# A change to a kernel

A Trainium2 kernel in Tile. Each change is traced through the code before it is run; then its result is given, and at the end why.

## The inputs

From the reference program:

~~~python
D_MODEL = 2048
BATCH = 1
SEQ = 256
DEPTH = 1
MEM_LEN = 256
N_BRANCH = 4
MIX_WIDTH = D_MODEL // 4
NSA_HEAD_DIM = 64
NSA_HEADS = MIX_WIDTH // NSA_HEAD_DIM
NSA_KV_GROUPS = 2
NSA_GQA = NSA_HEADS // NSA_KV_GROUPS
NSA_N_BRANCH = 3
NSA_CMP_LEN = 32
NSA_CMP_STRIDE = 16
NSA_SEL_BLOCK = 64
NSA_N_SEL = 16
NSA_WINDOW = 512
NSA_Q_BLOCK = 128
NSA_FORCE_SCORE = 1e6
HGRN_HEAD_DIM = 128
HGRN_HEADS = MIX_WIDTH // HGRN_HEAD_DIM
HGRN_CHUNK = 64
HGRN_F_MIN = 1e-6
POOL_WINDOWS = (2, 4, 8, 16)
POOL_GROUPS = 4
POOL_GROUP_DIM = MIX_WIDTH // POOL_GROUPS
SG_CHUNK = 128
SG_HEADS = 4
SG_HEAD_DIM = MIX_WIDTH // SG_HEADS
X_HEADS = 4
X_HEAD_DIM = 128
X_WIDTH = X_HEADS * X_HEAD_DIM
D_FF = 5632
CONV_WIDTH = 3
LN_EPS = 1e-5
NEG_INF = -1e30
DEEPNORM_ALPHA = (2 * DEPTH) ** 0.25
DEEPNORM_BETA = (8 * DEPTH) ** -0.25
W_IN_COLS = sum(IN_SPLITS)
kernel_name = 'hybrid_nsa_hgrn2_pool_sgu_deepnorm'
~~~

The reference program's inputs, by name, type and shape:

~~~text
x: float32 [1, 256, 2048]
mem: float32 [1, 256, 2048]
w_in: float32 [1, 2048, 13080]
nsa_cmp_pos: float32 [1, 2, 32, 64]
nsa_cmp_w: float32 [1, 2, 32, 64, 64]
hgrn_lb_logits: float32 [1, 512]
hgrn_norm_g: float32 [1, 512]
pool_w: float32 [1, 4, 128, 128]
pool_scale: float32 [1, 512]
sg_ln_g: float32 [1, 512]
sg_ln_b: float32 [1, 512]
sg_w: float32 [1, 4, 128, 128]
sg_b: float32 [1, 4, 128]
w_branch: float32 [1, 4, 512, 2048]
w_mix_out: float32 [1, 2048, 2048]
ln_mix_g: float32 [1, 2048]
ln_mix_b: float32 [1, 2048]
mem_ln_g: float32 [2048]
mem_ln_b: float32 [2048]
xattn_q: float32 [1, 2048, 512]
xattn_k: float32 [1, 2048, 512]
xattn_v: float32 [1, 2048, 512]
xattn_o: float32 [1, 512, 2048]
ln_x_g: float32 [1, 2048]
ln_x_b: float32 [1, 2048]
ffn_in: float32 [1, 2048, 11264]
ffn_conv_w: float32 [1, 3, 5632]
ffn_conv_b: float32 [1, 5632]
ffn_out: float32 [1, 5632, 2048]
ln_ffn_g: float32 [1, 2048]
ln_ffn_b: float32 [1, 2048]
~~~

## The kernel

This version passes the check below. Parts that the changes do not touch are left out, as marked.

~~~python
from contextlib import ExitStack
import numpy as np
import concourse.bass as bass
import concourse.tile as tile
from concourse import mybir
from concourse._compat import with_exitstack
F32 = mybir.dt.float32
F32R = mybir.dt.float32r
AF = mybir.ActivationFunctionType
ALU = mybir.AluOpType
AX = mybir.AxisListType
P = 128
T = 256
D = 2048
FF = 5632
EPS = 1e-5
ALPHA = 2.0 ** 0.25
NEG = -1e32
C_ID = 0
C_D0 = 128
C_D1 = 256
C_DC = 512
C_RM = 544
C_EPS = 545
C_MEMG = 546
C_MEMB = 562
C_MIXG = 578
C_MIXB = 594
C_LXG = 610
C_LXB = 626
C_PSC = 642
C_CW = 646
C_CB = 778
C_POS = 822
C_SEL = 886
C_END = 1014
LEVELS = (64, 32, 16, 8, 4, 2, 1)
CH_F, CH_Q, CH_I, CH_G = "hf", "hq", "hi", "hg"
@with_exitstack
def trunk_kernel(ctx: ExitStack, tc: tile.TileContext, A, out: bass.AP):
    nc = tc.nc
    ctx.enter_context(tc.manual_schedule())
    p_raw = ctx.enter_context(tc.tile_pool(name="raw", bufs=3))
    p_wh = ctx.enter_context(tc.tile_pool(name="wh", bufs=4))
    p_wl = ctx.enter_context(tc.tile_pool(name="wl", bufs=4))
    p_g = ctx.enter_context(tc.tile_pool(name="g", bufs=32))
    p_h = ctx.enter_context(tc.tile_pool(name="h", bufs=8))
    p_c = ctx.enter_context(tc.tile_pool(name="c", bufs=1))
    p_s = ctx.enter_context(tc.tile_pool(name="s", bufs=8))
    p_mm = ctx.enter_context(tc.tile_pool(name="mm", bufs=4, space=bass.MemoryType.PSUM))
    p_sd = ctx.enter_context(tc.tile_pool(name="sd", bufs=4, space=bass.MemoryType.PSUM))
    uid = [0]
    def nm(s):
        uid[0] += 1
        return f"{s}_{uid[0]}"
    def g_tile(shape, dt=F32, s="g"):
        return p_g.tile(shape, dt, tag="g", name=nm(s))
    def h_tile(shape, dt=F32, s="h"):
        return p_h.tile(shape, dt, tag="h", name=nm(s))
    def s_tile(n, s="s"):
        return p_s.tile([P, n], F32, tag=f"s{n}", name=nm(s))
    def mm_ps(s="mm"):
        return p_mm.tile([P, 512], F32, tag="mm", name=nm(s))
    def sd_ps(s="sd"):
        return p_sd.tile([P, 512], F32, tag="sd", name=nm(s))
    def rf(ap):
        return ap.bitcast(F32)
    V, S, G, PE = nc.vector, nc.scalar, nc.gpsimd, nc.tensor
    def split(h_out, l_out, src):
        S.copy(h_out, src)
        V.tensor_sub(l_out, src, rf(h_out))
    units = A["units"]
    st = {"dma": 0, "prep": 0}
    raws = {}
    preps = {}
    xraw = []
    XT = []
    def issue_x(k0, n):
        r = xraw[k0 // 4]
        nc.sync.dma_start(r[:, k0 % 4:k0 % 4 + n, :], A["xT"][:, k0:k0 + n, :])
    def issue_dma():
        u = st["dma"]
        if u >= len(units):
            return
        src, n = units[u]
        if u < 4:
            xraw.append(g_tile([P, 4, T], s="xtraw"))
        r = p_raw.tile([P, 4, n], F32, tag="raw", name=nm("raw"))
        rr = r.rearrange("p a n -> p (a n)")
        if u == 0:
            issue_x(0, 1)
            for q in range(4):
                nc.sync.dma_start(rr[:, q * n:(q + 1) * n], src[:, q * n:(q + 1) * n])
                if q < 3:
                    issue_x(q + 1, 1)
        else:
            if u < 4:
                issue_x(4 * u, 4)
            nc.sync.dma_start(rr, src)
        raws[u] = r
        st["dma"] += 1
    deep = 290
    spill = {i for i in range(8, deep) if i % 3 == 2}
    def prep_one():
        i = st["prep"]
        u, hh = divmod(i, 2)
        if u >= len(units):
            return
        while st["dma"] <= u:
            issue_dma()
        n = units[u][1]
        r = raws[u]
        if i in spill:
            wh, wl = g_tile([P, 2, n], F32R, s="wh"), g_tile([P, 2, n], F32R, s="wl")
        else:
            wh = p_wh.tile([P, 2, n], F32R, tag="wh", name=nm("wh"))
            wl = p_wl.tile([P, 2, n], F32R, tag="wl", name=nm("wl"))
        if i < 8:
            x2 = g_tile([P, 2, 2, T], F32R, s="xT")
            XT.append(x2)
            step_ = 1 if i < 2 else 2
            for q in range(0, 2, step_):
                split(x2[:, q:q + step_, 0, :], x2[:, q:q + step_, 1, :], xraw[u][:, 2 * hh + q:2 * hh + q + step_, :])
                split(wh[:, q:q + step_, :], wl[:, q:q + step_, :], r[:, 2 * hh + q:2 * hh + q + step_, :])
        else:
            split(wh, wl, r[:, 2 * hh:2 * hh + 2, :])
        preps[i] = (wh, wl)
        st["prep"] += 1
        if hh == 1:
            del raws[u]
            issue_dma()
    cur = [0]
    def next_half(ahead=None):
        i = cur[0]
        cur[0] += 1
        if ahead is None:
            ahead = 4 if 8 <= i < deep - 4 else 2
        prep_to(i + ahead)
        return preps.pop(i)
    def prep_to(i):
        while st["prep"] <= min(i, 2 * len(units) - 1):
            prep_one()
    active = []
    def step():
        for gen in list(active):
            try:
                next(gen)
            except StopIteration:
                active.remove(gen)
    def drain():
        while active:
            step()
    def tm_half(ps, X, hb, nk, w, t):
        wh, wl = w
        n = wh.shape[2]
        for j in range(2):
            first = hb == 0 and j == 0
            last = hb == nk // 2 - 1 and j == 1
            xh = X[hb][:, j, 0, t * P:(t + 1) * P]
            xl = X[hb][:, j, 1, t * P:(t + 1) * P]
            PE.matmul(ps[:, :n], xh, wh[:, j, :], start=first, stop=False)
            PE.matmul(ps[:, :n], xh, wl[:, j, :], start=False, stop=False)
            PE.matmul(ps[:, :n], xl, wh[:, j, :], start=False, stop=last)
    def skewed(parts, evac, ahead=0):
        base = cur[0]
        ws = []
        for t in range(2):
            for k, (ps, X, hb, nk, ev) in enumerate(parts):
                if t == 0:
                    ws.append(next_half(min(2, len(parts) - 1 - k) if not ahead else ahead))
                tm_half(ps[t], X, hb, nk, ws[k], t)
                if ev is not None:
                    evac(ps[t], ev, t)
                if t == 1 and not ahead:
                    prep_to(base + len(parts) + k)
                step()
    def chunk_tm(X, nk, evac):
        ps = [mm_ps(), mm_ps()]
        for hb in range(nk // 2):
            w = next_half()
            for t in range(2):
                tm_half(ps[t], X, hb, nk, w, t)
            if hb == nk // 2 - 1:
                evac(ps)
            step()
    def chunk_fm(X, nk, evac, alloc=None):
        ps = [(alloc or mm_ps)() for _ in range(4)]
        for hb in range(nk // 2):
            wh, wl = next_half()
            for c in range(4):
                for j in range(2):
                    first = hb == 0 and j == 0
                    last = hb == nk // 2 - 1 and j == 1
                    x2 = X[hb][:, j, :, :].rearrange("p a t -> p (a t)")
                    if first:
                        PE.matmul(ps[c], wh[:, j, c * P:(c + 1) * P], x2, start=True, stop=False)
                    PE.matmul(ps[c][:, :T], wl[:, j, c * P:(c + 1) * P], X[hb][:, j, 0, :], start=False, stop=False)
                    if not first:
                        PE.matmul(ps[c], wh[:, j, c * P:(c + 1) * P], x2, start=False, stop=last)
            if hb == nk // 2 - 1:
                evac(ps)
            step()
    def fm_sum(dst, ps, scale=1.0, shape=None):
        tmp = h_tile([P, T], s="fmt")
        S.activation(tmp, ps[:, T:], AF.Copy, scale=scale)
        src, t2 = ps[:, :T], tmp[:, :]
        if shape is not None:
            src, t2 = shape(src), shape(t2)
        V.scalar_tensor_tensor(dst, src, scale, t2, op0=ALU.mult, op1=ALU.add)
    cst = p_c.tile([P, C_END], F32, tag="cst", name="cst")
    ident = cst[:, C_ID:C_ID + P]
    eps = cst[:, C_EPS:C_EPS + 1]
    def consts():
        while st["dma"] < 4:
            yield
        nc.sync.dma_start(cst, A["cst"])
    def load(name, shape, s, pool=g_tile):
        t_ = pool(shape, s=s)
        G.dma_start(t_, A[name])
        return t_
    def load_row(name, n, s, pool=h_tile):
        t_ = pool([P, n], s=s)
        G.dma_start(t_, A[name].partition_broadcast(P))
        return t_
    BR = {}
    def br_alloc(n):
        BR[n] = [g_tile([P, 2, 2, T], F32R, s=f"br{n}") for _ in range(2)]
    done = set()
    hg = {}
    def hg_f(ps):
        fs = g_tile([P, 2, 512], s="hgf")
        for t in range(2):
            S.activation(fs[:, t, :], ps[t], AF.Sigmoid)
        hg["f"] = fs
    def hg_q(ps):
        hg["qk"] = [g_tile([P, 4, 2, P], s="qk") for _ in range(2)]
        for h in range(4):
            tmp = h_tile([P, T], s="fmt")
            S.copy(tmp, ps[h][:, T:])
            for t in range(2):
                V.tensor_add(hg["qk"][t][:, h, 1, :], ps[h][:, t * P:(t + 1) * P], tmp[:, t * P:(t + 1) * P])
        hg["q_ok"] = True
    def hg_i(ps):
        iv = g_tile([P, 2, 512], s="hgi")
        for t in range(2):
            S.copy(iv[:, t, :], ps[t])
        hg["i"] = iv
    def hg_g(ps):
        sg = g_tile([P, 2, 512], s="hgs")
        ng = load_row("norm_g", 512, "ng")
        for t in range(2):
            S.activation(sg[:, t, :], ps[t], AF.Silu)
            V.tensor_mul(sg[:, t, :], sg[:, t, :], ng)
        hg["sg"] = sg
    def hgrn():
        while st["dma"] < 5:
            yield
        lg = h_tile([P, 512], s="lg")
        nc.sync.dma_start(lg, A["lb_logits"].partition_broadcast(P))
        lbt = h_tile([P, 512], s="lb")
        oml = h_tile([P, 512], s="oml")
        hgm_raw = g_tile([P, 1024], s="hgmr")
        nc.sync.dma_start(hgm_raw, A["hgM"][:, 0:1024])
        hgm_raw2 = h_tile([P, 512], s="hgmr2")
        nc.sync.dma_start(hgm_raw2, A["hgM"][:, 640:1152])
        yield
        V.tensor_sub(lbt, lg, lg)
        S.activation(lbt, lbt, AF.Exp)
        yield
        V.reciprocal(oml, lbt)
        yield
        V.tensor_mul(lbt, lbt, oml)
        V.tensor_sub(lbt, lbt, lbt)
        V.tensor_scalar(oml, lbt, -1.0, 1.0, op0=ALU.mult, op1=ALU.add)
        hgm = g_tile([P, 1024], F32R, s="hgm")
        G.tensor_copy(hgm, hgm_raw)
        hgm2 = h_tile([P, 512], F32R, s="hgm2")
        G.tensor_copy(hgm2, hgm_raw2)
        hmask = load("hgmask", [P, 8, P], "hmask")
        yield
        while "f" not in hg:
            yield
        fs = hg["f"]
        lf = g_tile([P, 2, 512], s="lf")
        for t in range(2):
            f = fs[:, t, :]
            V.tensor_mul(f, f, oml)
            V.tensor_add(f, f, lbt)
            V.tensor_scalar(f, f, 1e-6, None, op0=ALU.max)
            S.activation(lf[:, t, :], f, AF.Ln)
            V.tensor_scalar(f, f, -1.0, 1.0, op0=ALU.mult, op1=ALU.add)
# ... lines 292 to 294 left out
        for t in range(2):
            split(lh[:, t, :], ll[:, t, :], lf[:, t, :])
            yield
        while "q_ok" not in hg:
            yield
        qk = hg["qk"]
# ... lines 301 to 306 left out
        at = {}
        xs = {}
        def stage_a(h, t):
            x = g_tile([P, 8, P], s="X")
            for q in range(2):
                pe = sd_ps()
                for k, w in enumerate((lh, ll)):
                    c0 = t * P + q * 512
                    lhsT = w[:, t, h * P:(h + 1) * P]
                    rhs = hgm[:, c0:c0 + 512] if c0 + 512 <= 1024 else hgm2
                    PE.matmul(pe, lhsT, rhs, start=k == 0, stop=k == 1)
                S.activation(x[:, 4 * q:4 * q + 4, :], pe.rearrange("p (l t) -> p l t", l=4), AF.Exp)
            b = qk[t][:, h, :, :]
            ci, l0 = (0, 1) if t == 0 else (7, 0)
            V.tensor_mul(x[:, ci, :], x[:, ci, :], b[:, t, :])
            for n, m in enumerate(LEVELS):
                v = bass.AP(tensor=b.tensor, offset=b.offset, ap=[list(b.ap[0]), [2 * m, P // (2 * m)], [P + m, 2], [1, m]])
                xv = x[:, l0 + n, :].rearrange("p (b two m) -> p b two m", two=2, m=m)
                V.tensor_tensor(xv, xv, v, op=ALU.mult)
            xs[h, t] = (x, ci, l0)
        def stage_b(h, t):
            x, ci, l0 = xs[h, t]
            pm = g_tile([P, 8, P], s="Pm")
            for q in range(2):
                pp = sd_ps()
                for r in range(4):
                    n = 4 * q + r
                    o = pp[:, r * P:(r + 1) * P]
                    if n < 7:
                        PE.matmul(o, x[:, l0 + n, :], x[:, l0 + n, :], start=True, stop=True)
                    else:
                        PE.matmul(o, qk[t][:, h, 0, :], qk[t][:, h, 1, :], start=True, stop=True)
                V.tensor_mul(pm[:, 4 * q:4 * q + 4, :], pp.rearrange("p (l t) -> p l t", l=4), hmask[:, 4 * q:4 * q + 4, :])
            a = h_tile([P, 3, P], s="At") if t == 0 else at[h]
            at[h] = a
            V.tensor_reduce(out=a[:, t, :], in_=pm.rearrange("p l t -> p t l"), axis=AX.X, op=ALU.add)
            if t == 1:
# ... lines 344 to 347 left out
                del xs[h, 0], xs[h, 1]
        ot = [None, None]
        while "i" not in hg or "sg" not in hg:
            yield
        iv, sg = hg["i"], hg["sg"]
        on = g_tile([P, 2, 512], s="hgo")
        hss = s_tile(8, "hss")
        def stage_c(h):
            a = at[h]
            po = sd_ps()
            hs = slice(h * P, (h + 1) * P)
            PE.matmul(po[:, :P], a[:, 0, :], iv[:, 0, hs], start=True, stop=True)
            PE.matmul(po[:, P:2 * P], a[:, 2, :], iv[:, 0, hs], start=True, stop=False)
            PE.matmul(po[:, P:2 * P], a[:, 1, :], iv[:, 1, hs], start=False, stop=True)
            S.copy(on[:, :, hs], po[:, :2 * P].rearrange("p (t c) -> p t c", t=2))
            sq = h_tile([P, 2, P], s="sq")
            for t in range(2):
                S.activation(sq[:, t, :], on[:, t, hs], AF.Square, accum_out=hss[:, 2 * h + t:2 * h + t + 1])
        its = [(h, t) for h in range(4) for t in range(2)]
        for n, (h, t) in enumerate(its):
            stage_a(h, t)
            yield
            stage_b(h, t)
            if n >= 3 and t == 1:
                stage_c(h - 1)
        yield
# ... lines 374 to 410 left out
    def ns_q(ps):
        qt = g_tile([P, 4, T], s="nq")
        for j in range(4):
            fm_sum(qt[:, j, :], ps[j], scale=0.125)
        ns["q"] = qt
    def ns_v(ps):
        vp = ns["vp"]
        gs = s_tile(48, "gs")
        for t in range(2):
            pv = ps[t][:, :T].rearrange("p (b g e) -> p b g e", b=2, g=2)
            for g in range(2):
                S.copy(vp[:, t, :, g, 64 * g:64 * g + 64], pv[:, :, g, :])
            S.activation(gs[:, 24 * t:24 * t + 24], ps[t][:, T:T + 24], AF.Sigmoid)
        gv = gs[:, 0:24].rearrange("p (j n g) -> p j n g", j=4, n=3)[:, :, 0, :]
        V.tensor_scalar(gv, gv, cst[:, C_RM:C_RM + 1], None, op0=ALU.mult)
        ns["gs"] = gs
    def nsa_pre():
        ns["kb"] = g_tile([P, 2, 2, T], s="kb")
        G.memset(ns["kb"], 0.0)
        yield
        ns["vp"] = g_tile([P, 2, 2, 2, P], s="vp")
        G.memset(ns["vp"], 0.0)
        ns["kcb"] = p_c.tile([P, 2, 16], F32, tag="kcb", name="kcb")
        G.memset(ns["kcb"], 0.0)
        yield
    def nsa():
        while "kc" not in ns:
            yield
        wts = []
# ... lines 440 to 443 left out
        tbs = []
        for kv, nme in enumerate(("kc", "vc")):
            src = ns[nme]
            tb = h_tile([P, 32, 16], s="tb")
            V.memset(tb[:, :, 15:16], 0.0)
            ov = bass.AP(tensor=src.tensor, offset=src.offset, ap=[list(src.ap[0]), [1, 32], [16, 15]])
            pos = cst[:, C_POS + 32 * kv:C_POS + 32 * kv + 32]
            V.tensor_tensor(tb[:, :, 0:15], ov, pos.unsqueeze(2).to_broadcast([P, 32, 15]), op=ALU.add)
# ... lines 452 to 455 left out
        for kv in range(2):
            pc = sd_ps()
            for i in range(4):
                u = 4 * kv + i
                w = wts[u]
                for l in range(8):
                    tv = tbs[kv][:, 8 * i + l, :]
                    first, last = i == 0 and l == 0, i == 3 and l == 7
                    PE.matmul(pc[:16, :P], tv, w[:, l, :], start=first, stop=last)
                if u + 2 < 8:
                    w = g_tile([P, 8, P], s="wc")
# ... lines 467 to 481 left out
        for g in range(2):
            r = slice(64 * g, 64 * g + 64)
            S.copy(kcb[r, g, 0:15], pk[r, 0:15])
        while "q" not in ns or "gs" not in ns:
            yield
        qt, kb, vp, gs = ns["q"], ns["kb"], ns["vp"], ns["gs"]
# ... lines 488 to 518 left out
        def stage_s(j, t):
            n = P * (t + 1)
            dd = cst[:, C_D0:C_D0 + P] if t == 0 else cst[:, C_D1:C_D1 + T]
            sp = g_tile([P, 4, n], s="S")
            mx = s_tile(4, "mx")
            sm = s_tile(4, "sm4")
            lhsT = qt[:, j, t * P:(t + 1) * P]
            for b in range(2 - (t == 0)):
                ps = sd_ps()
                if t == 0:
                    PE.matmul(ps, lhsT, kbv[:, :, 0:P], start=True, stop=True)
                    for g in range(2):
                        V.scalar_tensor_tensor(sp[:, g::2, :], dd.unsqueeze(1).to_broadcast([P, 2, P]), 2.0 ** -(4 * g + j + 1),
                                               ps.rearrange("p (b g s) -> p b g s", b=2, g=2)[:, :, g, :], op0=ALU.mult, op1=ALU.add)
                else:
                    PE.matmul(ps, lhsT, kb[:, b, :, :].rearrange("p g s -> p (g s)"), start=True, stop=True)
                    for g in range(2):
# ... lines 536 to 542 left out
            for n_ in range(4):
                V.tensor_scalar(sp[:, n_, :], sp[:, n_, :], sm[:, n_:n_ + 1], None, op0=ALU.mult)
            pr[j, t] = sp
        pts = {}
        def stage_t(j, t):
            sp = pr.pop((j, t))
            pt_s = g_tile([P, t + 1, 4, P], s="PT")
            for k in range(t + 1):
                pt = sd_ps()
                for n_ in range(4):
                    PE.transpose(pt[:, n_ * P:(n_ + 1) * P], sp[:, n_, k * P:(k + 1) * P], ident)
                if k == 0:
                    S.copy(pt_s[:, k, :, :], pt.rearrange("p (n t) -> p n t", n=4))
                else:
                    V.tensor_copy(pt_s[:, k, :, :], pt.rearrange("p (n t) -> p n t", n=4))
            pts[j, t] = pt_s
# ... lines 559 to 571 left out
        its = [(j, t) for t in range(2) for j in range(4)]
        for n in range(len(its) + 3):
            if n >= 3:
                stage_o(*its[n - 3])
            if 2 <= n < len(its) + 2:
                stage_t(*its[n - 2])
            yield
            if n < len(its):
                stage_s(*its[n])
            yield
        done.add(0)
    pl = {}
    def pl_c(ps):
        c = g_tile([P, 2, 512], s="plc")
        for t in range(2):
            S.copy(c[:, t, :], ps[t])
        pl["c"] = c
    def pool_mix():
# ... lines 590 to 594 left out
        pw = load("pool_w", [P, 4, P], "pw", pool=h_tile)
        while "c" not in pl or 0 not in done:
            yield
        c = pl["c"]
        br_alloc(2)
        yield
        for g in range(4):
# ... lines 602 to 611 left out
            y = h_tile([P, T], s="ply")
            V.tensor_scalar(y, py[:, :T], cst[:, C_PSC + g:C_PSC + g + 1], None, op0=ALU.mult)
            o = BR[2][g // 2]
            split(o[:, g % 2, 0, :], o[:, g % 2, 1, :], y)
# ... lines 616 to 618 left out
    def sg_v(ps):
        v = g_tile([P, 2, 512], s="sgv")
        for t in range(2):
            S.activation(v[:, t, :], ps[t], AF.Gelu_apprx_tanh)
        sgs["v"] = v
    def sg_u(ps):
        u = g_tile([P, 4, T], s="sgu")
        for c in range(4):
            fm_sum(u[:, c, :], ps[c])
        S.activation(u, u, AF.Gelu_apprx_tanh)
        sgs["u"] = u
    def sgu():
        while "v" not in sgs or 0 not in done:
            yield
        lng = load_row("sg_ln_g", 512, "slg")
        lnb = load_row("sg_ln_b", 512, "slb")
        wm = load("sg_wT", [P, 4, P], "wm", pool=h_tile)
        G.affine_select(out=wm, in_=wm, pattern=[[0, 4], [1, P]], compare_op=ALU.is_ge, fill=0.0, base=0, channel_multiplier=-1)
        v = sgs["v"]
        yield
# ... lines 639 to 651 left out
        G.dma_start(sb, A["sg_b"].partition_broadcast(P))
        while "u" not in sgs:
            yield
        u = sgs["u"]
# ... lines 656 to 668 left out
        done.add(3)
    active.append(consts())
    active.append(hgrn())
    chunk_tm(XT, 16, hg_f)
    chunk_fm(XT, 16, hg_q)
    chunk_tm(XT, 16, hg_i)
    active.append(nsa_pre())
    chunk_tm(XT, 16, hg_g)
    chunk_fm(XT, 16, ns_kv)
    active.append(nsa())
    chunk_tm(XT, 16, ns_v)
    chunk_fm(XT, 16, ns_q)
    chunk_tm(XT, 16, sg_v)
    active.append(sgu())
    chunk_fm(XT, 16, sg_u)
    active.append(pool_mix())
    chunk_tm(XT, 16, pl_c)
    MT = []
    def to_fm(tm, dst):
        for t in range(2):
            pt = sd_ps()
            for k in range(4):
                PE.transpose(pt[:, k * P:(k + 1) * P], tm[:, t, k * P:(k + 1) * P], ident)
            for q in range(2):
                o = dst[q]
                split(o[:, :, 0, t * P:(t + 1) * P], o[:, :, 1, t * P:(t + 1) * P],
                      pt[:, q * 256:(q + 1) * 256].rearrange("p (j t) -> p j t", j=2))
            yield
    def merge(dc, m, k, n):
        sig = g_tile([P, 2, 512], s="sig")
        def ev_gate(ps):
            for t in range(2):
                S.activation(sig[:, t, :], ps[t], AF.Sigmoid)
        def ev_y(ps):
            for t in range(2):
                if k == 0:
                    V.tensor_mul(m[:, t, :], ps[t], sig[:, t, :])
                else:
                    V.tensor_mul(sig[:, t, :], ps[t], sig[:, t, :])
                    V.tensor_add(m[:, t, :], m[:, t, :], sig[:, t, :])
        chunk_tm(XT, 16, ev_gate)
        while n not in done:
            step()
        chunk_tm(BR[n], 4, ev_y)
    for dc in range(4):
        m = g_tile([P, 2, 512], s="m")
        for k, n in enumerate((1, 0, 2, 3)):
            merge(dc, m, k, n)
        dst = [g_tile([P, 2, 2, T], F32R, s="mT") for _ in range(2)]
        MT += dst
        active.append(to_fm(m, dst))
    drain()
    def ln_stats(stt, t):
        mv = s_tile(2, "mv")
        V.bn_aggr(mv, stt[:, t, :, :].rearrange("p a b -> p (a b)"))
        rs = s_tile(1, "rs")
        S.activation(rs, mv[:, 1:2], AF.Sqrt, bias=eps)
        V.reciprocal(rs, rs)
        nmr = s_tile(1, "nmr")
        V.tensor_scalar(nmr, mv[:, 0:1], rs, -1.0, op0=ALU.mult, op1=ALU.mult)
        return rs, nmr, mv
    def fm_ln(z, stt, cg, cb, dst):
        for t in range(2):
            rs, nmr, _ = ln_stats(stt, t)
            S.activation(z[0][:, t, :], z[0][:, t, :], AF.Identity, bias=nmr, scale=rs)
            yield
            for n in range(4):
                if n < 3:
                    S.activation(z[n + 1][:, t, :], z[n + 1][:, t, :], AF.Identity, bias=nmr, scale=rs)
                pt = sd_ps()
                for k in range(4):
                    PE.transpose(pt[:, k * P:(k + 1) * P], z[n][:, t, k * P:(k + 1) * P], ident)
                yield
                affine_split(pt, n, t, cg, cb, dst)
                yield
    def tm_ln(z, stt, t, cg, cb, dst, wait):
        rs, nmr, _ = ln_stats(stt, t)
        def norm(n):
            zz = z[n][:, t, :]
            S.activation(zz, zz, AF.Identity, bias=nmr, scale=rs)
        norm(0)
        for _ in range(wait):
            yield
        for n in range(4):
            if n < 3:
                norm(n + 1)
            pt = sd_ps()
            for k in range(4):
                PE.transpose(pt[:, k * P:(k + 1) * P], z[n][:, t, k * P:(k + 1) * P], ident)
            affine_split(pt, n, t, cg, cb, dst)
            yield
    def affine_split(pt, n, t, cg, cb, dst):
        full = h_tile([P, 4, P], s="lnf")
        for k in range(4):
            c = 4 * n + k
            S.activation(full[:, k, :], pt[:, k * P:(k + 1) * P], AF.Identity, bias=cst[:, cb + c:cb + c + 1], scale=cst[:, cg + c:cg + c + 1])
        for q in range(2):
            o = dst[2 * n + q]
            split(o[:, :, 0, t * P:(t + 1) * P], o[:, :, 1, t * P:(t + 1) * P], full[:, 2 * q:2 * q + 2, :])
    def tm_affine(z, i):
        gg, bb = load_gain(i)
        yield
        for t in range(2):
            for n in range(4):
                h, r = divmod(n, 2)
                zz = z[n][:, t, :]
                G.tensor_mul(zz, zz, gg[h][:, 512 * r:512 * r + 512])
                G.tensor_add(zz, zz, bb[h][:, 512 * r:512 * r + 512])
                yield
    def load_gain(i):
        res = []
        for k in range(2):
            row = []
            for h in range(2):
                t_ = g_tile([P, 1024], s="gain")
                G.dma_start(t_, A["lnv"][2 * i + k, 1024 * h:1024 * h + 1024].partition_broadcast(P))
                row.append(t_)
            res.append(row)
        return res
    def new_x(k, s):
        return [g_tile([P, 2, 2, T], F32R, s=s) for _ in range(k)]
    MEMT = []
    def mem_gen():
        mt = []
        stt = s_tile(48, "stt")
        stv = stt.rearrange("p (t n s) -> p t n s", t=2, n=4)
        for n in range(4):
            t_ = g_tile([P, 2, 512], s="mem")
            G.dma_start(t_, A["memr"][n])
            mt.append(t_)
        yield
        yield
        for n in range(4):
            for t in range(2):
                V.bn_stats(stv[:, t, n, :], mt[n][:, t, :])
            yield
        MEMT.extend(new_x(8, "memT"))
        yield from fm_ln(mt, stv, C_MEMG, C_MEMB, MEMT)
    def residual(z, stv, done_t):
        def ev(ps, n, t):
            V.scalar_tensor_tensor(z[n][:, t, :], z[n][:, t, :], ALPHA, ps, op0=ALU.mult, op1=ALU.add)
            V.bn_stats(stv[:, t, n, :], z[n][:, t, :])
            if n == 3:
                done_t(t)
        return ev
    def residual_chunks(X, nk, z, stv, done_t, ahead=0):
        ev = residual(z, stv, done_t)
        nh = nk // 2
        todo = [(n, hb) for n in range(4) for hb in range(nh)]
        banks = {}
        for n, hb in todo[:-4]:
            if hb == 0:
                banks[n] = [mm_ps(), mm_ps()]
            w = next_half()
            for t in range(2):
                tm_half(banks[n][t], X, hb, nk, w, t)
            if hb == nh - 1:
                for t in range(2):
                    ev(banks[n][t], n, t)
            step()
        for n, hb in todo[-4:]:
            if n not in banks:
                banks[n] = [mm_ps(), mm_ps()]
        skewed([(banks[n], X, hb, nk, n if hb == nh - 1 else None) for n, hb in todo[-4:]], ev, ahead)
    def new_stats():
        stt = s_tile(48, "stt")
        return stt.rearrange("p (t n s) -> p t n s", t=2, n=4)
    z = []
    for n in range(4):
        t_ = g_tile([P, 2, 512], s="xr")
        G.dma_start(t_, A["xr"][n])
        z.append(t_)
    active.append(mem_gen())
    stv = new_stats()
    X1 = []
    def ln1(t):
        if t == 0:
            X1.extend(new_x(8, "x1T"))
        active.append(tm_ln(z, stv, t, C_MIXG, C_MIXB, X1, (5, 5)[t]))
    residual_chunks(MT, 16, z, stv, ln1)
    kt = g_tile([P, 4, T], s="kT")
    qx = g_tile([P, 4, T], s="qxT")
    def ev_to(dst):
        def ev(ps):
            for h in range(4):
                fm_sum(dst[:, h, :], ps[h])
        return ev
    def v_half(lo, hi):
        for hb in range(lo, hi):
            w = next_half()
            for t in range(2):
                tm_half(psv[t], MEMT, hb, 16, w, t)
            if hb == 7:
                vx = g_tile([P, 2, 512], s="vx")
                for t in range(2):
                    S.copy(vx[:, t, :], psv[t])
                va["v"] = vx
            step()
    chunk_fm(MEMT, 16, ev_to(kt))
    psv = [sd_ps(), sd_ps()]
    v_half(0, 4)
    drain()
    active.append(tm_affine(z, 0))
    chunk_fm(X1, 16, ev_to(qx))
    va = {}
    OX = new_x(2, "oxT")
    xscale = 128.0 ** -0.5
    def xattn():
        pps = []
        for t in range(2):
            pr = g_tile([P, 4, T], s="xP")
            mx = s_tile(4, "mx")
            sm = s_tile(4, "sm4")
            for q in range(2):
                sp = sd_ps()
                for r in range(2):
                    h = 2 * q + r
                    PE.matmul(sp[:, r * T:(r + 1) * T], qx[:, h, t * P:(t + 1) * P], kt[:, h, :], start=True, stop=True)
                V.tensor_reduce(out=mx[:, 2 * q:2 * q + 2], in_=sp.rearrange("p (r m) -> p r m", r=2), axis=AX.X, op=ALU.max)
                V.tensor_scalar(mx[:, 2 * q:2 * q + 2], mx[:, 2 * q:2 * q + 2], -xscale, None, op0=ALU.mult)
                for r in range(2):
                    h = 2 * q + r
                    S.activation(pr[:, h, :], sp[:, r * T:(r + 1) * T], AF.Exp, bias=mx[:, h:h + 1], scale=xscale, accum_out=sm[:, h:h + 1])
            V.reciprocal(sm, sm)
            for h in range(4):
                V.tensor_scalar(pr[:, h, :], pr[:, h, :], sm[:, h:h + 1], None, op0=ALU.mult)
            pps.append(pr)
            yield
        pvs = []
        for t in range(2):
            pr = pps[t]
            pt_s = g_tile([P, 2, 4, P], s="xPT")
            for k in range(2):
                pt = sd_ps()
                for h in range(4):
                    PE.transpose(pt[:, h * P:(h + 1) * P], pr[:, h, k * P:(k + 1) * P], ident)
                S.copy(pt_s[:, k, :, :], pt.rearrange("p (h t) -> p h t", h=4))
            pvs.append(pt_s)
            yield
        while "v" not in va:
            yield
        vx = va["v"]
        for t in range(2):
            po = sd_ps()
            for h in range(4):
                for k in range(2):
                    PE.matmul(po[:, h * P:(h + 1) * P], vx[:, k, h * P:(h + 1) * P], pvs[t][:, k, h, :], start=k == 0, stop=k == 1)
            for q in range(2):
                o = OX[q]
                split(o[:, :, 0, t * P:(t + 1) * P], o[:, :, 1, t * P:(t + 1) * P],
                      po[:, q * 256:(q + 1) * 256].rearrange("p (j t) -> p j t", j=2))
            yield
    active.append(xattn())
    v_half(4, 8)
    stv2 = new_stats()
    drain()
    X2 = []
    def ln2(t):
        if t == 0:
            X2.extend(new_x(8, "x2T"))
        active.append(tm_ln(z, stv2, t, C_LXG, C_LXB, X2, (4, 4)[t]))
    first = cur[0] + 4
    spill.update(range(first, first + 4))
    residual_chunks(OX, 4, z, stv2, ln2, ahead=4)
    UT = {}
    def ffn_gate(ps, c, gall):
        for k in range(4):
            f = 4 * c + k
            gt = h_tile([P, T + 2], s="gt")
            G.memset(gt[:, 0:2], 0.0)
            fm_sum(gt[:, 2:], ps[k])
            yield
            ac = h_tile([P, T], s="ac")
            cw = C_CW + 3 * f
            V.tensor_scalar(ac, gt[:, 0:T], cst[:, cw:cw + 1], cst[:, C_CB + f:C_CB + f + 1], op0=ALU.mult, op1=ALU.add)
            V.scalar_tensor_tensor(ac, gt[:, 1:T + 1], cst[:, cw + 1:cw + 2], ac, op0=ALU.mult, op1=ALU.add)
            V.scalar_tensor_tensor(ac, gt[:, 2:T + 2], cst[:, cw + 2:cw + 3], ac, op0=ALU.mult, op1=ALU.add)
            S.activation(gall[:, k, :], ac, AF.Silu)
            yield
    def ffn_up(ps, c, gall):
        for k in range(4):
            f = 4 * c + k
            u = h_tile([P, T], s="uf")
            fm_sum(u, ps[k])
            yield
            V.tensor_mul(u, u, gall[:, k, :])
            o = ut(f)
            split(o[:, f % 2, 0, :], o[:, f % 2, 1, :], u)
            yield
    def ut(f):
        if f // 2 not in UT:
            UT[f // 2] = g_tile([P, 2, 2, T], F32R, s="uT")
        return UT[f // 2]
    def ffn(c):
        gall = g_tile([P, 4, T], s="gall")
        chunk_fm(X2, 16, lambda ps: active.append(ffn_gate(ps, c, gall)))
        chunk_fm(X2, 16, lambda ps: active.append(ffn_up(ps, c, gall)), alloc=sd_ps)
    def up_first(up, gall):
        ps = [mm_ps(), mm_ps()]
        skewed([(ps, X2, hb, 16, None) for hb in range(4)], None)
        for hb in range(4, 8):
            w = next_half()
            for t in range(2):
                tm_half(ps[t], X2, hb, 16, w, t)
                if hb == 7:
                    S.copy(up[:, t, :], ps[t])
            step()
        def rest():
            yield
            for k in range(4):
                pt = mm_ps()
                for t in range(2):
                    PE.transpose(pt[:, t * P:(t + 1) * P], up[:, t, k * P:(k + 1) * P], ident)
                S.copy(upT[:, k, :], pt[:, :T])
                yield
            while not fin:
                yield
            for k in range(4):
                V.tensor_mul(upT[:, k, :], upT[:, k, :], gall[:, k, :])
                o = ut(k)
                split(o[:, k % 2, 0, :], o[:, k % 2, 1, :], upT[:, k, :])
                yield
        fin = []
        upT = g_tile([P, 4, T], s="upT")
        active.append(rest())
        def gate0(ps):
            def go():
                yield from ffn_gate(ps, 0, gall)
                fin.append(1)
            active.append(go())
        chunk_fm(X2, 16, gate0, alloc=sd_ps)
    up_first(g_tile([P, 2, 512], s="up0"), g_tile([P, 4, T], s="gall"))
    def save():
        yield from tm_affine(z, 1)
        for n in range(4):
            nc.sync.dma_start(A["x2"][n], z[n])
    active.append(save())
    for c in range(1, 11):
        ffn(c)
    z = []
    for n in range(4):
        t_ = g_tile([P, 2, 512], s="xr2")
        G.dma_start(t_, A["x2"][n])
        z.append(t_)
    gain3 = load_gain(2)
    stv3 = new_stats()
    def ln3(t):
        def go():
            rs, nmr, mv = ln_stats(stv3, t)
            for n in range(4):
                h, r = divmod(n, 2)
                zz = z[n][:, t, :]
                gg, bb = (gain3[k][h][:, 512 * r:512 * r + 512] for k in range(2))
                if n == 0:
                    V.scalar_tensor_tensor(zz, zz, mv[:, 0:1], gg, op0=ALU.subtract, op1=ALU.mult)
                    V.scalar_tensor_tensor(zz, zz, rs, bb, op0=ALU.mult, op1=ALU.add)
                else:
                    S.activation(zz, zz, AF.Identity, bias=nmr, scale=rs)
                    e = G if n == 2 else V
                    e.tensor_mul(zz, zz, gg)
                    e.tensor_add(zz, zz, bb)
                nc.sync.dma_start(out[t * P:(t + 1) * P, n * 512:(n + 1) * 512], zz)
                if t == 0:
                    yield
        active.append(go())
    residual_chunks(UT, 44, z, stv3, ln3)
    drain()
def _shape_constants():
    p = np.arange(P)
    s = np.arange(T)
    c = np.zeros((P, C_MEMG), np.float32)
    c[:, C_ID:C_ID + P] = np.eye(P)
    d0 = p[:, None] - s[None, :P]
    c[:, C_D0:C_D0 + P] = np.where(d0 >= 0, -d0, NEG)
    d1 = P + p[:, None] - s[None, :]
    c[:, C_D1:C_D1 + T] = np.where(d1 >= 0, -d1, NEG)
    for t in range(2):
        dc = P * t + p[:, None] - (16 * np.arange(15)[None, :] + 31)
        c[:, C_DC + 16 * t:C_DC + 16 * t + 15] = np.where(dc >= 0, -dc, NEG)
        c[:, C_DC + 16 * t + 15] = NEG
    c[:, C_RM] = p >= 31
    c[:, C_EPS] = EPS
    hm = np.zeros((P, 9, P), np.float32)
    u, t = p[:, None], p[None, :]
    hm[:, 0] = u > t
    hm[:, 8] = u <= t
    mask = np.zeros((P, 8, P), np.float32)
    for n, m in enumerate(LEVELS):
        mid = t // (2 * m) * (2 * m) + m
        right = t >= mid
        hm[:, 1 + n] = np.where(right, (u >= mid) & (u <= t), (u > t) & (u < mid))
        mask[:, n] = (u // (2 * m) == t // (2 * m)) & (u % (2 * m) < m) & (t % (2 * m) >= m)
    mask[:, 7] = u == t
    band = np.zeros((P, 4, 384), np.float32)
    full = np.arange(T)
    for g, w in enumerate((2, 4, 8, 16)):
        src, dst = full[:, None], full[None, :]
        cnt = np.minimum(dst + 1, w).astype(np.float32)
        b = np.where((src <= dst) & (src > dst - w), np.float32(1.0) / cnt, 0.0).astype(np.float32)
        b = b - (src == dst)
        band[:, g, :T] = b[:P, :]
        band[:, g, T:] = b[P:, P:]
    vm = np.zeros((P, 4, P), np.float32)
    for j in range(4):
        for g in range(2):
            r = j * 32 + g * 16
            vm[r:r + 15, j, g * 64:g * 64 + 64] = 1.0
    return c, hm.reshape(P, 1152), mask, band, vm
def _units(w, cols):
    k = w.shape[0]
    return np.ascontiguousarray(w[:, cols].reshape(k // 512, 4, P, -1).transpose(0, 2, 1, 3))
def _layout(i):
    L = {}
# ... lines 1082 to 1086 left out
    def blk(o):
        return np.arange(o, o + 512)
    seq = []
    for cols in (blk(b0 + 512), blk(b0), blk(b0 + 1024), blk(b0 + 1536), np.concatenate([kv[0], kv[1], kv[2], kv[4]])):
# ... lines 1091 to 1096 left out
    for dc in range(4):
        for n in (1, 0, 2, 3):
            seq.append(_units(w_in, blk(m0 + n * D + dc * 512)))
            w = wb[n][arows] if n == 0 else wb[n]
            seq.append(_units(w, blk(dc * 512)))
    for n in range(4):
# ... lines 1103 to 1109 left out
    for c in range(11):
        pair = [_units(fi, blk(c * 512)), _units(fi, blk(FF + c * 512))]
        seq += pair if c else pair[::-1]
    for n in range(4):
        seq.append(_units(i["ffn_out"][0], blk(n * 512)))
# ... lines 1115 to 1120 left out
    sel[:16] = np.tile(np.eye(16, dtype=np.float32), 8)
    def pv(a):
        return a.reshape(-1, P).T
    cw = i["ffn_conv_w"][0].reshape(3, 44, P).transpose(2, 1, 0).reshape(P, 132)
    pos = i["nsa_cmp_pos"][0]
# ... lines 1126 to 1142 left out
    L["lnv"] = np.stack([i["ln_mix_g"][0], i["ln_mix_b"][0], i["ln_x_g"][0], i["ln_x_b"][0], i["ln_ffn_g"][0], i["ln_ffn_b"][0]])
    return {k: np.ascontiguousarray(v) for k, v in L.items()}
def _unit_list(A):
    u = [(A["wa"][k], 512) for k in range(A["wa"].shape[0])]
    return u[:20] + [(A["wv"][k], 280) for k in range(4)] + u[20:]
def kernel(**inputs):
    import concourse.bacc as _bacc
# ... lines 1150 to 1154 left out
    for name, a in lay.items():
        arrays[f"in_{name}"] = a
        A[name] = nc.dram_tensor(f"in_{name}", a.shape, mybir.dt.from_np(a.dtype), kind="ExternalInput").ap()
    A["units"] = _unit_list(A)
    A["x2"] = nc.dram_tensor("x2_scratch", (4, P, 2, 512), F32, kind="Internal").ap()
    out = nc.dram_tensor("out_0", (T, D), F32, kind="ExternalOutput").ap()
    with _tile.TileContext(nc) as tc:
        trunk_kernel(tc, A, out)
    r = _run(nc, [arrays], core_ids=[0])
    return r.results[0]["out_0"].reshape(1, T, D)
~~~

## The check

Each version is built for the chip and then run in the instruction-level simulator with its race detector on. The run must end, and the outputs must be finite and agree with the reference within bounds. A version can fail by a data race, a semaphore race, a deadlock, NaN or inf, wrong values, a read of memory that it has not written, or a refusal by the build. The simulator fills memory that was never written with NaN and refuses most reads of bytes that still belong to an earlier tile. Tile gives a tile its slot at its first write; tiles of one tag take their slots in the order in which the code first writes them, while other ready work may be reordered; a deadlock over slots is found when the kernel is built.

## Change 1, to the kernel above

~~~diff
--- before.py
+++ after.py
@@ -34,6 +34,14 @@
 C_POS = 822
 C_SEL = 886
 C_END = 1014
+def PLAN(v0):
+    t = [3, 5, 7, 9] + [11, 12] + [13, 13, 14, 15, 15, 15] + [16, 16, 17, 17, 17, 17]
+    return {v0 + i: v0 + a for i, a in enumerate(t)}
+def PLAN2(v0):
+    t = [15, 15, 15, 15, 15, 15, 17, 17, 18, 19, 20, 21]
+    return {v0 + 6 + i: v0 + a for i, a in enumerate(t)}
+FS = 6
+WAIT2 = (5, 5)
 LEVELS = (64, 32, 16, 8, 4, 2, 1)
 CH_F, CH_Q, CH_I, CH_G = "hf", "hq", "hi", "hg"
 @with_exitstack
@@ -101,6 +109,7 @@
         st["dma"] += 1
     deep = 290
     spill = {i for i in range(8, deep) if i % 3 == 2}
+    plan, plan2 = {}, {}
     def prep_one():
         i = st["prep"]
         u, hh = divmod(i, 2)
@@ -135,7 +144,7 @@
         cur[0] += 1
         if ahead is None:
             ahead = 4 if 8 <= i < deep - 4 else 2
-        prep_to(i + ahead)
+        prep_to(plan.get(i, i + ahead))
         return preps.pop(i)
     def prep_to(i):
         while st["prep"] <= min(i, 2 * len(units) - 1):
@@ -161,18 +170,22 @@
             PE.matmul(ps[:, :n], xh, wh[:, j, :], start=first, stop=False)
             PE.matmul(ps[:, :n], xh, wl[:, j, :], start=False, stop=False)
             PE.matmul(ps[:, :n], xl, wh[:, j, :], start=False, stop=last)
-    def skewed(parts, evac, ahead=0):
+    def skewed(parts, evac, keep=None):
         base = cur[0]
         ws = []
         for t in range(2):
-            for k, (ps, X, hb, nk, ev) in enumerate(parts):
+            ps = keep[t] if keep else None
+            for k, (X, hb, nk, ev) in enumerate(parts):
                 if t == 0:
-                    ws.append(next_half(min(2, len(parts) - 1 - k) if not ahead else ahead))
-                tm_half(ps[t], X, hb, nk, ws[k], t)
+                    ws.append(next_half())
+                if ps is None:
+                    ps = mm_ps()
+                tm_half(ps, X, hb, nk, ws[k], t)
                 if ev is not None:
-                    evac(ps[t], ev, t)
-                if t == 1 and not ahead:
-                    prep_to(base + len(parts) + k)
+                    evac(ps, ev, t)
+                    ps = None
+                if t == 1:
+                    prep_to(plan2.get(base + k, base + len(parts) + k))
                 step()
     def chunk_tm(X, nk, evac):
         ps = [mm_ps(), mm_ps()]
@@ -811,25 +824,23 @@
             if n == 3:
                 done_t(t)
         return ev
-    def residual_chunks(X, nk, z, stv, done_t, ahead=0):
+    def residual_chunks(X, nk, z, stv, done_t, skew=4):
         ev = residual(z, stv, done_t)
         nh = nk // 2
         todo = [(n, hb) for n in range(4) for hb in range(nh)]
-        banks = {}
-        for n, hb in todo[:-4]:
+        ps = None
+        for n, hb in todo[:-skew]:
             if hb == 0:
-                banks[n] = [mm_ps(), mm_ps()]
+                ps = [mm_ps(), mm_ps()]
             w = next_half()
             for t in range(2):
-                tm_half(banks[n][t], X, hb, nk, w, t)
+                tm_half(ps[t], X, hb, nk, w, t)
             if hb == nh - 1:
                 for t in range(2):
-                    ev(banks[n][t], n, t)
+                    ev(ps[t], n, t)
+                ps = None
             step()
-        for n, hb in todo[-4:]:
-            if n not in banks:
-                banks[n] = [mm_ps(), mm_ps()]
-        skewed([(banks[n], X, hb, nk, n if hb == nh - 1 else None) for n, hb in todo[-4:]], ev, ahead)
+        skewed([(X, hb, nk, n if hb == nh - 1 else None) for n, hb in todo[-skew:]], ev, ps)
     def new_stats():
         stt = s_tile(48, "stt")
         return stt.rearrange("p (t n s) -> p t n s", t=2, n=4)
@@ -918,6 +929,11 @@
                 split(o[:, :, 0, t * P:(t + 1) * P], o[:, :, 1, t * P:(t + 1) * P],
                       po[:, q * 256:(q + 1) * 256].rearrange("p (j t) -> p j t", j=2))
             yield
+    v0 = cur[0]
+    o0, f0 = v0 + 4, v0 + 12
+    spill.update([o0 + 1, o0 + 3, o0 + 5, o0 + 6, o0 + 7, f0, f0 + 1])
+    plan.update(PLAN(v0))
+    plan2.update(PLAN2(v0))
     active.append(xattn())
     v_half(4, 8)
     stv2 = new_stats()
@@ -926,10 +942,8 @@
     def ln2(t):
         if t == 0:
             X2.extend(new_x(8, "x2T"))
-        active.append(tm_ln(z, stv2, t, C_LXG, C_LXB, X2, (4, 4)[t]))
-    first = cur[0] + 4
-    spill.update(range(first, first + 4))
-    residual_chunks(OX, 4, z, stv2, ln2, ahead=4)
+        active.append(tm_ln(z, stv2, t, C_LXG, C_LXB, X2, WAIT2[t]))
+    residual_chunks(OX, 4, z, stv2, ln2, skew=6)
     UT = {}
     def ffn_gate(ps, c, gall):
         for k in range(4):
@@ -965,8 +979,8 @@
         chunk_fm(X2, 16, lambda ps: active.append(ffn_up(ps, c, gall)), alloc=sd_ps)
     def up_first(up, gall):
         ps = [mm_ps(), mm_ps()]
-        skewed([(ps, X2, hb, 16, None) for hb in range(4)], None)
-        for hb in range(4, 8):
+        skewed([(X2, hb, 16, None) for hb in range(FS)], None, ps)
+        for hb in range(FS, 8):
             w = next_half()
             for t in range(2):
                 tm_half(ps[t], X2, hb, 16, w, t)
~~~

### Trace

1. The diff, in order.
 - `PLAN`, `PLAN2`, `FS = 6`, `WAIT2 = (5, 5)`: module-level look-ahead tables and counts.
 - `plan, plan2 = {}, {}` and `prep_to(plan.get(i, i + ahead))`: alter when weight halves are split (tags "wh", "wl", "g", "raw").
 - `skewed`: takes `keep`, allocates "mm" banks lazily, calls `next_half()` without an argument, and uses `plan2` in its t=1 pass.
 - `residual_chunks`: has `skew=4` and carries one `ps`.
 - At `v0`: seven new spill indices, and both tables are filled.
 - `ln2` uses `WAIT2`; the OX residual uses `skew=6`.
 - `up_first` skews `FS` halves and continues from there.

2. Half indices. Ten chunks of 8 halves give 80. Sixteen merges of 8+2 give 240. The MT residual covers 240..271, the MEMT chunk 272..279, `v_half(0, 4)` 280..283, and the X1 chunk 284..291. Thus `v0` = 292, `o0` = 296, `f0` = 304. OX uses 296..303, and the OX skew base is 298 = v0+6. `up_first` has base 304 = v0+12. Both match the offsets in `PLAN2`.

3. Bank handling in `skewed`. In the MT residual, `todo[:-4]` ends at (3, 3), so `ps` holds the pair for n=3 and is passed as `keep`. The t=0 pass uses keep[0] and evacuates at hb 7; t=1 takes keep[1]. No start flag is lost, because hb 0 ran earlier.
 In OX, `todo[:-6]` is (0,0),(0,1); both banks are evacuated and `ps = None`. The skew then calls `mm_ps()` at n=1, 2, 3 in each pass. Each first use has hb=0, j=0, hence `start=True`. One bank is in accumulation at a time out of four, and every evacuation precedes the reuse in code. In `up_first`, `ev` is None, so `ps` stays keep[t] for hb 0..5, and hb 6, 7 continue in `ps[t]`. A matmul without the start flag adds where the written bit is set, as the Trainium skill's "PSUM — Partial Sum Buffer" states; each group has a bank to itself, so its bits survive.

4. Does the planned window exceed four "wh" slots? Spilled halves are 297, 299, 301, 302, 303, 304, 305.
 - 292 prepares to 295: pool halves 292, 293, 294, 295, four.
 - 293 to 297: 293, 294, 295, 296, four.
 - 294 to 299: 294, 295, 296, 298, four.
 - 295 to 301: 295, 296, 298, 300, four.
 - 296 to 303: 296, 298, 300, three. 297 to 304 and 298 to 305 add only spilled halves.
 - 300 adds 306, 301 adds 307: 298, 300, 306, 307, four. 302 and 303 add nothing, and plan2 value 307 adds nothing.
 - 304 adds 308 after 298 and 300 are finished: three. 306 adds 309: four.
 - The t=1 pass: after 304 and 305 the limit is 309; after 306 it is 310; then 311, 312, 313, each after one release. Always four.
 After that, i=310 asks for 312 and i=311 for 313, both already there. This window fits.

5. The other callers of `skewed` lost `min(2, len(parts) - 1 - k)`. For MT, i = 268..271 and `8 <= i < deep - 4` holds, so ahead = 4. Half 267 prepared up to 271. In t=0, k=0 prepares 272, k=1 273, k=2 274, k=3 275. Spilled by `i % 3 == 2`: 269, 272, 275. Before k=2 the pool holds 268, 270, 271, 273. Half 274 needs a fifth slot, freed by 268, whose last read is the t=1 matmul at k=0, later in code. The earlier code waited for that read before preparing more. Is this a cycle?

6. Following the dependence. `S.copy` of 274 waits for TensorE's t=1, k=0 matmuls on 268. The TensorE work before those is t=0 on 270 and 271, both already split, with `ps[0]` and XT-like operand MT already written. The t=1 bank is keep[1], already allocated. Does any TensorE instruction in between need ScalarE or VectorE work queued behind 274? The active generators decide this.
 `mem_gen` uses 2 yields, 4 for statistics, and 18 in `fm_ln`, ending at about step 25; 28 steps precede the skew. The evacuation at t=0, k=3 appends `tm_ln`, which performs only statistics and `norm(0)`, then waits five yields: steps t0k3 and t1k0..t1k3. Its first transpose therefore comes after the skew. No TensorE instruction ahead of 268's last read depends on 274, so 268 is released even if ScalarE and VectorE hold strictly in order. The t=0 evacuation can stand behind the 274 subtraction on VectorE, but no t=1 matmul needs it.

7. Could the over-subscription be refused anyway? Only if the builder placed instructions in strict global code order despite `manual_schedule`. Its implementation is not printed, and the stated rule lets other ready work proceed. The dependency graph is acyclic, so a deadlock remains a risk rather than a derived result.

8. The final UT residual: i is past 286, so ahead = 2. In the last four, requests reach base+4 and base+5 but are capped by `2 * len(units) - 1` = base+3. Four pool halves are live, which fits.

9. "g" slots. In the MT skew: z 4, MT 8, MEMT 8, three spilled halves 6, total 26 of 32; X1's first write comes after MT's last read. At 295: z 4, MEMT 8, vx 1, xP 2, xPT 2, and 297, 299, 301 give 6, total at most 23; the four gain tiles have seen their last use by the end of the first `v_half` step, when only kT, qxT, z, MEMT, xP and few spills are live. After `drain()`: z 4, OX 2, seven spills 14, X2 8, total 28. Later tiles arrive as OX and the spills leave.

10. X2 order. `ln2(0)` is appended at t0k5; waits take that step and t1k0..k3, n=0 is written at t1k4 and n=1 at t1k5. `up_first` k=0 reads X2[0], and its steps k=0 and k=1 write n=2 and n=3 before k=4 reads X2[4]. `ln2(1)` starts at t1k5; its n=0 lands at up k=4, n=1 at k=5, and n=2 and n=3 at the next two steps. The t=1 reads of X2[0], X2[2], X2[4] come after these. X2[6] is read with hb 6, after both passes. Every read follows its write in code, so tile tracking orders it.

11. Operands keep their shapes, engines and memories. `ws[k]` holds each popped half through the t=1 pass, including spilled ones. `WAIT2` has two entries for t 0 and 1. The partly omitted `_layout` is not changed by this diff.

12. Weighing. No wrong value, unwritten read or race was found. The riskiest access is the write of half 274 while 268 still holds its slot; it is closed by `tm_half(ps, X, hb, nk, ws[k], t)` at t=1, k=0, which depends on nothing behind 274. The forecast is a pass, with a build-time slot deadlock at that point as the main alternative.

Verdict before the run: it passes the check (chance of passing: 66 in 100).

### Result

The version passed the check.

## Why change 1 passed

A near version deadlocked:

~~~text
DeadlockException: Deadlock detected!
Tile wh_1325_7514 (needed by I-7516, InstTensorCopy from kernel.py::77) is waiting for a slot of tag 'wh' of pool 'wh' (bufs=4); all of that tag's slots are held by wh_1284_7309, wh_1311_7424, wh_1318_7471, wh_1320_7481.
Tile raw_1345_7628 (needed by I-7629, InstDMACopy from kernel.py::106) is waiting for a slot of tag 'raw' of pool 'raw' (bufs=3); all of that tag's slots are held by raw_1322_7485, raw_1333_7570, raw_1340_7606.
If the tiles on a line above must be live at the same time, raise bufs= for their tag or give some of them another tag.
  line 1174, in kernel: with _tile.TileContext(nc) as tc:
~~~

From that version to this one:

~~~diff
--- before.py
+++ after.py
@@ -36,8 +36,9 @@
 C_END = 1014
 def PLAN(v0):
-    t = [5, 6, 7, 8] + [10, 11] + [12, 12, 12, 13, 13, 14] + [15, 15, 16, 17, 17, 18]
+    t = [3, 5, 7, 9] + [11, 12] + [13, 13, 14, 15, 15, 15] + [16, 16, 17, 17, 17, 17]
     return {v0 + i: v0 + a for i, a in enumerate(t)}
 def PLAN2(v0):
-    return {v0 + 6 + i: v0 + 14 for i in range(6)}
+    t = [15, 15, 15, 15, 15, 15, 17, 17, 18, 19, 20, 21]
+    return {v0 + 6 + i: v0 + a for i, a in enumerate(t)}
 FS = 6
 WAIT2 = (5, 5)
@@ -931,5 +932,5 @@
     v0 = cur[0]
     o0, f0 = v0 + 4, v0 + 12
-    spill.update(list(range(o0 + 2, o0 + 8)) + [f0, f0 + 1])
+    spill.update([o0 + 1, o0 + 3, o0 + 5, o0 + 6, o0 + 7, f0, f0 + 1])
     plan.update(PLAN(v0))
     plan2.update(PLAN2(v0))
~~~

The tightest place is the t=0 pass of `up_first`. Halves 306 to 309 fill the four "wh" slots. `PLAN` ends `[16, 16, 17, 17, 17, 17]`, so half 309 asks for nothing beyond 309. `PLAN2` gives 309, 309, 310, 311, 312, 313, so 310 is split only after the t=1 matmuls on 306 are in the code.

The near version's `PLAN` ends in 18, so at t=0, k=5 it split 310. Counting names by `uid` identifies the tiles: `wh_1284_7309`, `wh_1311_7424`, `wh_1318_7471` and `wh_1320_7481` are 306 to 309, and `wh_1325_7514` is 310.

Its copy on ScalarE waits for 306's last read, the t=1 matmul at k=2, which reads `X2[2]`. The t=1 part of `X2[2]` comes from `affine_split` in the step just after that copy. Its activations are on ScalarE too, behind the copy: a cycle. The "raw" line follows: `raw_1322_7485` feeds 310, and `raw_1345_7628` is asked for three units later.

The rule comes from the message (four slots, all held) and the code, where `tc.manual_schedule()` has ScalarE issue its instructions in the order written. The message prints only the slot waits; the edge through `X2[2]` is derived from the code.

The trace in hindsight. The forecast was right. Step 4 decided it: a recount gives at most four pool halves live from 292 to 313, and it reads `PLAN2`'s limits 309, 309, 310 correctly. It did not see that `tm_ln` makes a fifth half fatal there.

Step 9 is false: "seven spills 14, X2 8, total 28". Half 297 is consumed before the six-part skew, so at most six spills, 12 tiles, are live when X2 comes in; the total is at most 26.

Step 7 rested on a guess about `manual_schedule`. The pass settles that 274's early split in the MT skew builds; step 6's reason holds, since no TensorE work before 268's last read needs anything behind 274. Nothing was run on a chip.

To carry over. When a look-ahead table lets a weight half be split before the oldest slot holder is read, check whether that read needs an operand, such as a layer-norm output, made later on the same in-order engine as the split.
